# A change to a kernel

A Trainium2 kernel in raw Bass. Each change is traced through the code before it is run; then its result is given, and at the end why.

## The inputs

From the reference program:

~~~python
D_MODEL = 1024
BATCH = 1
SEQ = 512
DEPTH = 1
MEM_LEN = 256
HEAD_DIM = 64
ATTN_WIDTH = D_MODEL // 2
N_Q_HEADS = ATTN_WIDTH // HEAD_DIM
N_KV_HEADS = N_Q_HEADS // 4
Q_PER_KV = N_Q_HEADS // N_KV_HEADS
WINDOW = 128
BLOCK = 128
CONV_CH = D_MODEL // 4
CONV_WIDTH = 31
MEM_WIDTH = D_MODEL // 4
N_MEM_HEADS = MEM_WIDTH // HEAD_DIM
MIX_WIDTH = ATTN_WIDTH + CONV_CH + MEM_WIDTH
ROPE_THETA = 500000.0
ROPE_DIM = HEAD_DIM // 4
D_FF = 256 * math.ceil(8 * D_MODEL / 3 / 256)
EPS = 1e-6
Q_COLS = N_Q_HEADS * HEAD_DIM
KV_COLS = N_KV_HEADS * HEAD_DIM
GLU_COLS = 2 * CONV_CH
MQ_COLS = N_MEM_HEADS * HEAD_DIM
IN_COLS = Q_COLS + 2 * KV_COLS + GLU_COLS + MQ_COLS
SPLITS = [Q_COLS, Q_COLS + KV_COLS, Q_COLS + 2 * KV_COLS, Q_COLS + 2 * KV_COLS + GLU_COLS]
DEPTH_2 = 2
N_MIXERS = 2
N_HEADS = 16
N_KV_HEADS_2 = 4
GROUP = N_HEADS // N_KV_HEADS_2
IDX_HEADS = 8
IDX_DIM = 64
TOPK_MAX = 256
Q_BLOCK = 128
ROPE_THETA_2 = 10000.0
CONV_WIDTH_2 = 3
NORM_EPS = 1e-6
def setup_inputs(seed=0):
    out = dict(first_inputs(seed))
    for name, value in second_inputs(seed + 1).items():
        if name != "x":
            out[name + "_2"] = value
    return out
def setup_inputs(seed=0):
    import zlib
    import numpy as np
    out = dict(_drawn_inputs(seed))
    spreads = {}
    factors = {'g_q': 7.972,
     'g_k': 7.877,
     'sinks': 64.0,
     'b_dw': 3.859,
     'g_conv_ln': 2.918,
     'b_conv_ln': 8.0,
     'g_mem': 8.0,
     'g_mq': 8.0,
     'g_mk': 8.0,
     'norm1_g_2': 4.602,
     'norm2_g_2': 7.299,
     'attn_q_norm_g_2': 8.0,
     'attn_k_norm_g_2': 8.0,
     'idx_k_ln_g_2': 8.0,
     'idx_k_ln_b_2': 8.0}
    for name, (base, spread) in spreads.items():
        noise = np.random.default_rng([zlib.crc32(name.encode()), seed]).standard_normal(out[name].shape)
        drawn = base * np.exp(spread * noise) if base else spread * noise
        out[name] = __import__('jax').numpy.asarray(drawn.astype(out[name].dtype))
    for name, factor in factors.items():
        out[name] = (out[name] * factor).astype(out[name].dtype)
    return out
~~~

## The kernel

This version passes the check below. Parts that the changes do not touch are left out, as marked.

~~~python
from contextlib import ExitStack
import math
import numpy as np
import concourse.bass as bass
from concourse import mybir
ALU = mybir.AluOpType
ACT = mybir.ActivationFunctionType
F32 = mybir.dt.float32
F32R = mybir.dt.float32r
BF16 = mybir.dt.bfloat16
I32 = mybir.dt.int32
AX_X = mybir.AxisListType.X
P = 128
T = 512
D = 1024
KC = D // P
FF = 2816
FC = FF // P
M = 256
TT = T // P
MT = M // P
HD = 64
HV = HD + 1
RING = 4
LEAD = 3
WT = KC * P
DOWN_CUTS = (0, 6, 12, 17, 22)
UP_JOBS = 2 * FC
DOWN_JOBS = 4 * KC
ADA = 512
ADA_STEPS = 2 * 6 * D // ADA
ADA_PER_FFN = 8
# ... lines 33 to 62 left out
        self.sem, self.keys, self.given = sem, list(keys), 0
# ... lines 64 to 69 left out
def build(nc, A, out):
    ctx = ExitStack()
    with ctx:
        def sem(name):
            return ctx.enter_context(nc.semaphore(name))
        def keep(name, cols, dt=F32):
            return ctx.enter_context(nc.sbuf_tensor(name, [P, cols], dt))
        x = keep("x", KC * T)
        h_hi = keep("h_hi", KC * T, F32R)
        h_lo = keep("h_lo", KC * T, F32R)
        w_raw = keep("w_raw", RING * WT)
        w_hi = keep("w_hi", RING * WT, F32R)
        w_lo = keep("w_lo", RING * WT, F32R)
        tmp = keep("tmp", 4 * T)
        ssum = keep("ssum", T)
        ada_raw = keep("ada_raw", 2 * 2 * ADA)
        ada_sum = keep("ada_sum", ADA)
        ps = ctx.enter_context(nc.psum_tensor("ps", [P, 8 * T], F32))
        def stage_memory(wanted):
            with ExitStack() as s:
                return [s.enter_context(nc.sbuf_tensor(n, [P, c], dt)) for n, c, dt in wanted]
        hid_hi, hid_lo = stage_memory([("hid_hi", FC * T, F32R), ("hid_lo", FC * T, F32R)])
# ... lines 92 to 99 left out
        _, outA_lo, outA_hi = stage_memory([("under_outA", 4 * P, F32), ("outA_lo", KC * T, F32R), ("outA_hi", KC * T, F32R)])
        (matsB, _, qB, kB, vB, qi, ki, _, dmask, score, relu, pB, pTB, qnB, hsB, hrB, ropB, kraw,
         ident16B, mask16B, qscB, qnsB, osbB) = \
            stage_memory([
# ... lines 104 to 106 left out
                ("pTB", 4 * T, F32), ("qnB", 2 * T, F32), ("hsB", 2 * T, F32), ("hrB", T, F32), ("ropB", 2 * T, F32),
                ("kraw", T, F32), ("ident16B", P, BF16), ("mask16B", 2 * P, BF16), ("qscB", 64, F32), ("qnsB", 64, F32),
# ... lines 109 to 114 stand in the diff
        keep("stage_room", 2 * FC * T)
        ones = keep("ones", P)
        cols = keep("cols", NCOLS)
        modc = keep("modc", 2 * 6 * KC)
# ... lines 119 to 126 left out
        small = keep("small", 4 * 12)
        top8 = keep("top8", 8)
        shifted = keep("shifted", 8)
        qstd = keep("qstd", 8 * 8)
# ... lines 131 to 136 stand in the diff
        tab_one, tab_two, tab_sin, tab_cos = (ada_raw[:, n * T:(n + 1) * T] for n in range(4))
        def bank(n):
            return ps[:, n * T:(n + 1) * T]
        def chunk(t, k, width=T):
            return t[:, k * width:(k + 1) * width]
# ... lines 142 to 144 left out
        def f32(ap):
            return ap.bitcast(F32)
# ... lines 147 to 151 left out
        TILES_A = ["g0", "a0", "kA", "g1", "a1", "vA", "qA0", "qA1", "qA2", "qA3", "mq0", "mq1",
                   "mk0", "mk1", "mv0", "mv1"]
        TILES_B = ["ki", "wi", "qi0", "qi1", "qi2", "qi3", "vB0", "vB1", "kB0", "kB1"] + [f"qB{t}" for t in range(8)]
        first_job, at = {}, 0
# ... lines 156 to 167 left out
        w_in = [sem(f"w_in{s}") for s in range(RING)]
        w_hi_done = sem("w_hi_done")
        w_lo_done = sem("w_lo_done")
        job_done = sem("job_done")
        silu_done = sem("silu_done")
        hid_done = sem("hid_done")
        hid_hi_done = sem("hid_hi_done")
        hid_lo_done = sem("hid_lo_done")
# ... lines 176 to 206 left out
        y_lo_done = sem("y_lo_done")
        out_done = sem("out_done")
# ... lines 209 to 214 stand in the diff
        SPREAD_AT = {n: (0, 2) if n else (1, 0) for n in RAW}
        SHIFTED = range(3, 7)
        def ada_from(n):
            return 2 if n == 0 else 1
# ... lines 219 to 408 left out
        def after(eng, marks, key):
            eng.wait_ge(marks.sem, marks.value[key])
# ... lines 411 to 416 stand in the diff
            def load(first, i, step, src):
                slot, width = first % RING, src.shape[-1]
                sp.wait_ge(w_lo_done, i * step + (first + 1))
                sp.dma_start(w_raw[:, slot * WT:slot * WT + width], src).then_inc(w_in[slot], 16)
# ... lines 421 to 424 left out
            def ffn(n):
                J = first_job[f"ffn{n}"]
                if n:
                    for s in range(4):
                        up_tile(n, 0, s)
# ... lines 430 to 436 stand in the diff
                             .rearrange("a p n -> (a p) n"))
            def project(stage, count):
                J = first_job[stage]
                with sp.Fori(0, count // 4) as i:
                    for s in range(4):
                        load(J + s, i, 4, tile_of(WEIGHTS[stage], i * 4 + s))
            sp.dma_start(cols[:, :], A["cols"]).then_inc(consts_in, 16)
# ... lines 444 to 451 left out
            def swap_halves(t):
# ... lines 453 to 464 left out
                half = 8 if t in TILES_A else HD // 2
# ... lines 466 to 494 left out
        def _(pool):
# ... lines 496 to 518 left out
            def split(first):
                slot = first % RING
                pool.wait_ge(w_hi_done, first + 1)
                pool.wait_ge(w_lo_done, first + RING)
                for half in range(2):
                    at = slot * WT + half * WT // 2
                    low = pool.tensor_tensor(w_lo[:, at:at + WT // 2], w_raw[:, at:at + WT // 2],
                                             f32(w_hi[:, at:at + WT // 2]), ALU.subtract)
                low.then_inc(w_lo_done, 1)
# ... lines 528 to 608 left out
        def _(pe):
# ... lines 610 to 622 left out
            def moving(k, lo=0, width=T):
                return h_hi[:, k * T + lo:k * T + lo + width], h_lo[:, k * T + lo:k * T + lo + width]
# ... lines 625 to 640 left out
            def first_two(js, n, pairs=1):
# ... lines 642 to 649 left out
                for pair in range(pairs):
                    last = pair == pairs - 1
# ... lines 652 to 666 left out
            def ffn(n):
                J = first_job[f"ffn{n}"]
                N = 2 * n
                def up(i, first=False, normed_first=None):
                    if first:
                        first_two(J, N, RAW_PAIRS.get(N, 1))
                    if normed_first == 0:
                        pe.wait_ge(hid_done, i * 2 + (n * FC + 1))
                        take(J + 1, i)
                        for k in range(KC):
                            pe.wait_ge(h_lo_done, N * KC + k + 1)
                            for s in range(2):
                                mm = product(None, bank(s), [(weights(J + s, k), moving(k))], k == 0, k == KC - 1)
                                if k == KC - 1:
                                    mm.then_inc(job_done, 1)
                    for s in range(2 * RAW_PAIRS.get(N, 1) if first else 2 if normed_first == 0 else 0, 4):
                        if s % 2 == 0:
                            pe.wait_ge(hid_done, i * 2 + (n * FC + s // 2 + 1))
                        take(J + s, i)
# ... lines 686 to 695 stand in the diff
                        take(js, i, 8)
                        c0, c1 = DOWN_CUTS[part], DOWN_CUTS[part + 1]
                        product(None, bank(4 + tile),
                                [(weights(js, c - c0), (chunk(hid_hi, c), chunk(hid_lo, c))) for c in range(c0, c1)],
                                part == 0, part == 3).then_inc(job_done, 1)
# ... lines 701 to 709 stand in the diff
                with pe.Fori(0, KC // 4) as i:
                    for s in range(4):
# ... lines 712 to 747 left out
            def tile_job(tiles, stage, m, n_norm, between):
# ... lines 749 to 752 left out
                dest = tile_bank(t)
# ... lines 754 to 1036 left out
            def valuesB(pair):
                _, j, b = pair
# ... lines 1039 to 1066 left out
        def _(act):
            def split(first, i, step):
                slot = first % RING
                act.wait_ge(w_in[slot], i * (16 * step // RING) + 16 * (first // RING + 1))
                act.wait_ge(job_done, i * step + (first + 1))
                act.activation(chunk(w_hi, slot, WT), chunk(w_raw, slot, WT), ACT.Copy).then_inc(w_hi_done, 1)
            def lead(first, i=0, step=4):
                if first + LEAD < JOBS or step > 4:
                    split(first + LEAD, i, step)
# ... lines 1076 to 1083 left out
            def norm(n, shift):
# ... lines 1085 to 1093 left out
                if n == 0:
                    for early in range(RING, RING + 2):
                        split(RAW[n] + early, 0, 4)
                for k in range(KC):
                    act.wait_ge(normed, KC * n + k + 1)
                    if k < KC - 1:
# ... lines 1100 to 1106 stand in the diff
                        act.activation(ada_sum[:, :], ada_sum[:, :], ACT.Silu).then_inc(silu_done, 1)
            def tables(which, sign):
                after(act, g_misc, (which, "clamp"))
                act.activation(tab_sin, tab_one, ACT.Sin, scale=sign).then_inc(a_misc.at((which, "sin")), 1)
                act.activation(tab_two, tab_one, ACT.Abs).then_inc(a_misc.at((which, "abs")), 1)
                after(act, a_misc, (which, "abs"))
                act.activation(tab_cos, tab_two, ACT.Sin, bias=tiny[:, 1:2], scale=-1.0)\
                    .then_inc(a_misc.at((which, "cos")), 1)
# ... lines 1115 to 1121 stand in the diff
                                lead(J + 3, i)
                        elif not (first and s == 0):
# ... lines 1124 to 1129 stand in the diff
                            act.wait_ge(gate_scaled, n + 2 if n else u + 1)
                            if n < 2:
                                act.activation(chunk(tmp, u), chunk(tmp, u), ACT.Silu).then_inc(silu_done, 1)
                            else:
                                act.activation(chunk(tmp, u), chunk(tmp, u), ACT.Silu, bias=shift_out(2 * n, 0))\
                                    .then_inc(silu_done, 1)
                        elif s % 2 == 0:
                            act.wait_ge(job_done, i * 4 + (J + s + 1 + RING))
                            act.wait_ge(hid_done, i * 2 + (F + 1))
                            act.activation(chunk(tmp, u), bank(s), ACT.Silu).then_inc(silu_done, 1)
                        else:
# ... lines 1141 to 1156 stand in the diff
                    tables(("tabA", "tabB")[n], col(("sign_a", "sign_b")[n]))
                if n < 3:
# ... lines 1159 to 1165 stand in the diff
                J = first_job[stage]
                with act.Fori(0, KC // 4) as i:
# ... lines 1168 to 1205 left out
            def query_std(which, count):
                mine = [QUERIES[which == "B"].index(t) for t in TURNED_SQUARES if t[1] == which]
                first, last = 2 * TT * mine[0], 2 * TT * (mine[-1] + 1)
# ... lines 1209 to 1213 left out
                act.activation(qstd[:, last:count], bank(4 if which == "B" else 7)[:, last:count], ACT.Sqrt, bias=tiny[:, 0:1],
                               scale=1.0 / HD).then_inc(a_misc.at("std" + which), 1)
# ... lines 1216 to 1414 left out
        def _(dve):
            def split(first, i=0, step=4):
                slot = first % RING
                dve.wait_ge(w_hi_done, i * step + (first + 1))
                dve.tensor_tensor(chunk(w_lo, slot, WT), chunk(w_raw, slot, WT), f32(chunk(w_hi, slot, WT)),
                                  ALU.subtract).then_inc(w_lo_done, 1)
            def lead(first, i=0, step=4):
                if first + LEAD < JOBS or step > 4:
                    split(first + LEAD, i, step)
# ... lines 1424 to 1431 left out
            def update_x(r, j, b, gates, job, i, step):
                dve.wait_ge(job_done, i * step + (job + 1 + RING))
                here = x[:, bass.ds(j * T, T)]
                dve.scalar_tensor_tensor(here, bank(b), gates[:, bass.ds(j, 1)], here, ALU.mult, ALU.add)\
                    .then_inc(x_done, 1)
# ... lines 1437 to 1441 left out
            def shift_through(n, q):
                job, acc = RAW[n] + q, shift_sum(n, q)
# ... lines 1444 to 1453 left out
            def norm(n, gain, shift):
# ... lines 1455 to 1464 left out
                rstd, ring = bank(6), 3
                if n == 0:
                    ring = 2
                    dve.tensor_copy(ssum[:, :], rstd).then_inc(rstd_kept, 1)
                    dve.wait_ge(rstd_kept, 1)
                    dve.wait_ge(job_done, 2 + RING)
                    dve.tensor_tensor(ada_sum[:, :], bank(0), ssum[:, :], ALU.mult).then_inc(gate_scaled, 1)
                    dve.tensor_tensor(chunk(tmp, 2), bank(1), ssum[:, :], ALU.mult).then_inc(up_scaled, 1)
                for k in range(KC + 1):
# ... lines 1474 to 1480 stand in the diff
                        dve.wait_ge(silu_done, 1)
# ... lines 1482 to 1488 stand in the diff
                    dve.tensor_copy(ssum[:, :], rstd).then_inc(rstd_kept, 1)
                    dve.wait_ge(rstd_kept, n + 1)
                if n in SHIFTED:
                    after(dve, p_misc, f"shift{n}")
                    for s in range(2):
                        width = shift_sum(n, s).shape[-1]
# ... lines 1495 to 1500 stand in the diff
                                         col(g, 0, KC), ALU.add, ALU.mult).then_inc(d_misc.at(f"geff{n}"), 1)
            def ffn(n, gain, shift, gates, next_gain=None):
                norm(2 * n, gain, shift)
# ... lines 1504 to 1526 left out
                def ada_total(a):
                    dve.wait_ge(ada_back_in, a * 64 + 64)
                    dve.tensor_reduce(ada_four[:, :], ada_back.rearrange("p (b q) -> p q b", q=4), AX_X, ALU.add)\
                        .then_inc(ada_four_done, 1)
# ... lines 1531 to 1544 stand in the diff
                            if totals and s == 3:
                                ada_total(i + (n * ADA_PER_FFN - ada_from(n) - 1))
# ... lines 1547 to 1568 left out
                        elif s % 2:
                            dve.wait_ge(job_done, i * 4 + (J + s + 1 + RING))
                            dve.wait_ge(silu_done, i * 2 + (n * FC + u + 1))
                            dve.wait_ge(hid_lo_done, i * 2 + (n * FC + u + 1))
                            dve.tensor_tensor(chunk(tmp, 2 + u), chunk(tmp, u), bank(s), ALU.mult)\
                                .then_inc(hid_done, 1)
# ... lines 1575 to 1587 stand in the diff
                                sum_x(2 * n + 1, i * 2 + t, t)
                            if next_gain is not None:
# ... lines 1590 to 1596 stand in the diff
                    up(ada_from(n), True)
# ... lines 1598 to 1605 stand in the diff
                    gains(2 * n - 2, f"n1_{n - 1}", 6 * n - 5, 12 * n)
                    gains(2 * n - 1, f"n2_{n - 1}", 6 * n - 2, 12 * n)
# ... lines 1608 to 1614 stand in the diff
                J = first_job[stage]
                clear_sum(r)
                for i in range(KC // 4):
                    for s in range(4):
                        if stage == "outC" or i * 4 + s + LEAD >= KC:
                            if i * 4 + s + LEAD == KC:
                                dve.wait_ge(w_lo_done, J + KC + RING)
# ... lines 1622 to 1667 left out
            def pair_max(pair, qns):
                n, q = keys_of(pair), query_column(pair)
                top_, shift = small2(0, pair), small2(1, pair)
# ... lines 1671 to 1693 left out
            def keep_turned(pair, pT, width):
                X = PAIRS.index(pair)
# ... lines 1696 to 2014 left out
    for n, (gate, up, down, l) in enumerate(ffns):
# ... lines 2016 to 2053 left out
~~~

## The check

Each version is built for the chip and then run in the instruction-level simulator with its race detector on. The run must end, and the outputs must be finite and agree with the reference within bounds. A version can fail by a data race, a semaphore race, a deadlock, NaN or inf, wrong values, a read of memory that it has not written, or a refusal by the build. The simulator fills memory that was never written with NaN and refuses most reads of bytes that still belong to an earlier tile.

## Change 1, to the kernel above

~~~diff
--- before.py
+++ after.py
@@ -109,6 +109,9 @@
                 ("osbB", 4 * P, F32)])
         _, ada_turned = stage_memory([("under_turned", 42 * T, F32), ("ada_turned", ADA, F32)])
         _, raw2_hi, raw2_lo = stage_memory([("under_raw2", 28 * T, F32), ("raw2_hi", KC * T, F32R), ("raw2_lo", KC * T, F32R)])
+        _, t_hi, t_lo = stage_memory([("under_t", 6 * T, F32), ("t_hi", 8 * T, F32R), ("t_lo", 8 * T, F32R)])
+        _, hid_whole = stage_memory([("under_hid", FC * T, F32), ("hid_whole", FC * T, F32)])
+        _, t_sum, h_whole = stage_memory([("under_sums", (FC + 10) * T, F32), ("t_sum", 4 * T, F32), ("h_whole", KC * T, F32)])
         zc, _, c_sb, tap, y_hi, y_lo = stage_memory([
             ("zc", 2 * (PAD_B + T), F32), ("roomC", 508, F32), ("c_sb", 2 * T, F32), ("tap", 2 * T, F32), ("y_hi", KC * T, F32R),
             ("y_lo", KC * T, F32R)])
@@ -131,6 +134,7 @@
         qinv = keep("qinv", 8 * 8)
         wi = keep("wi", TT * 8)
         spare = keep("spare", 1)
+        shift_gap = keep("shift_gap", KC // 2)
         ada_four = keep("ada_four", ADA // P)
         ada_room = nc.dram_tensor("ada_room", (P, 4 * TT), F32).ap()
         ada_part, ada_back = wi[:, 0:4 * TT], wi[:, 4 * TT:8 * TT]
@@ -209,6 +213,19 @@
         swaps_cleared = sem("swaps_cleared")
         pos_in = sem("pos_in")
         prep = sem("prep")
+        t_sum_done = sem("t_sum_done")
+        t_hi_done = sem("t_hi_done")
+        t_lo_done = sem("t_lo_done")
+        shift_gap_done = sem("shift_gap_done")
+        w_sum_done = sem("w_sum_done")
+        first_hi_done = sem("first_hi_done")
+        first_lo_done = sem("first_lo_done")
+        third_hi_done = sem("third_hi_done")
+        third_lo_done = sem("third_lo_done")
+        part_done = sem("part_done")
+        part_kept = sem("part_kept")
+        up_sum_done = sem("up_sum_done")
+        gate_sum_done = sem("gate_sum_done")
         RAW = {n: first_job[stage] for n, stage in enumerate(("ffn0", "mixA", "ffn1", "mixB", "ffn2", "mixC", "ffn3"))}
         RAW_PAIRS = {n: 2 if n == 0 else 1 for n in RAW}
         TOTAL_AT = {n: (0, 1) if n else (0, KC - 2) for n in RAW}
@@ -411,6 +428,54 @@
         def after_nth(eng, marks, n):
             if n >= 0:
                 eng.wait_ge(marks.sem, n + 1)
+        HT = T // 2
+        HW = WT // 2
+        UNIT0 = 4
+        UNITS = FC - UNIT0
+        SEVEN = (3,)
+        PART = {"A11": 1, "A12": 2, "S2": 3, "S1": 4, "S3": 5}
+        KEPT = {"A11": 1, "S2": 2, "S1": 3, "S3": 4}
+        W_SUM = {"S3": 1, "S1": 2, "S2": 3, "S4": 4}
+        def unit_job(n, u):
+            return first_job[f"ffn{n}"] + 2 * u
+        def nth_unit(n, u):
+            return UNITS * SEVEN.index(n) + u - UNIT0
+        def half_of(n, name):
+            slot = {"A11": 0, "A12": 0, "S3": 1, "S2": 2, "S4": 2, "S1": 3, "A22": 3}[name]
+            at = ((first_job[f"ffn{n}"] + slot) % RING) * WT
+            return at + (HW if name in ("A12", "S4", "A22") else 0)
+        def raw_half(n, u, which):
+            slot = (unit_job(n, u) + which // 2) % RING
+            return w_raw[:, slot * WT + (which % 2) * HW:slot * WT + (which % 2 + 1) * HW]
+        def raw_arrived(eng, n, u, i, which):
+            job = unit_job(n, u) + which
+            eng.wait_ge(w_in[job % RING], i * 16 + 16 * (job // RING + 1))
+        def unit_bank(u, what):
+            at = (4 if u % 2 == 0 else 0) + "aebc".index(what)
+            return ps[:, at * T:at * T + HT]
+        def two_banks(at):
+            return ps[:, at * T:(at + 2) * T].rearrange("p (h t) -> p h t", h=2)[:, :, 0:HT]
+        def up_banks(u):
+            return two_banks(4 if u % 2 == 0 else 0)
+        def gate_banks(u):
+            return two_banks(6 if u % 2 == 0 else 2)
+        def gate_sum(u):
+            return chunk(tmp, u % 2)
+        def kept_part(u, name):
+            if name in ("A11", "S2"):
+                at = (u % 2) * T + (HT if name == "S2" else 0)
+            else:
+                at = 2 * T + (HT if name == "S1" else 0)
+            return tmp[:, at:at + HT]
+        def sum_room(n):
+            return ada_raw[:, 0:HW]
+        def t_place(t, k):
+            return t[:, k * WT:(k + 1) * WT]
+        def t_room(k, f=None):
+            at = (k % 2) * WT
+            return t_sum[:, at:at + WT] if f is None else t_sum[:, at + f * HT:at + (f + 1) * HT]
+        def fresh(n, k, ring):
+            return chunk(h_whole, k) if n % 2 == 0 and n // 2 in SEVEN else chunk(tmp, k % ring)
         block = ctx.enter_context(nc.Block())
         @block.sync
         def _(sp):
@@ -430,7 +495,10 @@
                 with sp.Fori(1, FC // 2) as i:
                     for s in range(4):
                         up_tile(n, i, s)
-                with sp.Fori(0, KC) as j:
+                if n in SEVEN:
+                    for s in range(8):
+                        load(J + UP_JOBS + s, 0, 4, A[f"down{n}"][s % 2, :, DOWN_CUTS[s // 2] * P:DOWN_CUTS[s // 2 + 1] * P])
+                with sp.Fori(2 if n in SEVEN else 0, KC) as j:
                     for s in range(4):
                         load(J + UP_JOBS + s, j, 4,
                              A[f"down{n}"][bass.ds(j, 1), :, DOWN_CUTS[s] * P:DOWN_CUTS[s + 1] * P]
@@ -686,10 +754,46 @@
                         ready = (lambda k: pe.wait_ge(h_lo_done, N * KC + k + 1)) if s == normed_first else None
                         product(ready, bank(s), [(weights(J + s, k), moving(k)) for k in range(KC)], True, True)\
                             .then_inc(job_done, 1)
-                def down(i):
+                def half_product(dest, name, moving_of, first, last):
+                    at = half_of(n, name)
+                    for c in range(KC // 2):
+                        cut = slice(at + c * P, at + (c + 1) * P)
+                        m_hi, m_lo = moving_of(c)
+                        pe.matmul(dest, w_hi[:, cut], m_hi, start=first and c == 0, stop=False, skip_group_check=not first)
+                        pe.matmul(dest, w_hi[:, cut], m_lo, start=False, stop=False, skip_group_check=not first)
+                        mm = pe.matmul(dest, w_lo[:, cut], m_hi, start=False, stop=c == KC // 2 - 1, skip_group_check=not first)
+                    return mm
+                def t_moving(f):
+                    return lambda k: (t_hi[:, k * WT + f * HT:k * WT + (f + 1) * HT],
+                                      t_lo[:, k * WT + f * HT:k * WT + (f + 1) * HT])
+                def h_moving(row, half):
+                    return lambda k: moving(row * (KC // 2) + k, half * HT, HT)
+                def unit(i, e):
+                    u = UNIT0 + e
+                    m, F, g = nth_unit(n, u), n * FC + u, unit_job(n, u)
+                    a, b, c = (unit_bank(u, what) for what in "abc")
+                    pe.wait_ge(hid_done, i * 2 + (F + 1))
+                    pe.wait_ge(first_lo_done, i * 2 + (m + 1))
+                    half_product(a, "A11", h_moving(0, 0), True, False).then_inc(part_done, 1)
+                    half_product(b, "A12", h_moving(1, 0), True, True).then_inc(part_done, 1)
+                    pe.wait_ge(w_lo_done, i * 4 + (g + 1 + RING))
+                    pe.wait_ge(part_kept, i * 8 + (4 * m + KEPT["A11"]))
+                    half_product(a, "S2", t_moving(1), False, False).then_inc(part_done, 1)
+                    pe.wait_ge(w_lo_done, i * 4 + (g + 2 + RING))
+                    half_product(c, "S1", t_moving(0), True, False).then_inc(part_done, 1)
+                    pe.wait_ge(third_lo_done, i * 2 + (m + 1))
+                    pe.wait_ge(part_kept, i * 8 + (4 * m + KEPT["S2"]))
+                    half_product(a, "S3", t_moving(2), False, False).then_inc(part_done, 1)
+                    pe.wait_ge(part_kept, i * 8 + (4 * m + KEPT["S1"]))
+                    half_product(c, "S4", h_moving(1, 1), False, True).then_inc(job_done, 1)
+                    pe.wait_ge(part_kept, i * 8 + (4 * m + KEPT["S3"]))
+                    half_product(a, "A22", t_moving(3), False, True).then_inc(job_done, 1)
+                def down(i, by_parts=False):
                     for s in range(8):
-                        tile, part = s // 4, s % 4
+                        tile, part = (s % 2, s // 2) if by_parts else (s // 4, s % 4)
                         js = J + UP_JOBS + s
+                        if by_parts and s == 0:
+                            pe.wait_ge(hid_done, n * FC + FC - 2 + 3)
                         pe.wait_ge(hid_lo_done, n * FC + DOWN_CUTS[part + 1] + 2)
                         if part == 0:
                             pe.wait_ge(x_done, i * 2 + (8 * (2 * n + 1) + tile - 1))
@@ -701,9 +805,17 @@
                 up(0, True, 2)
                 if n == 0:
                     up(1, False, 0)
-                with pe.Fori(2 if n == 0 else 1, FC // 2) as i:
-                    up(i)
-                with pe.Fori(0, KC // 2) as i:
+                if n in SEVEN:
+                    up(1)
+                    pe.wait_ge(t_lo_done, KC // 2 * (SEVEN.index(n) + 1))
+                    with pe.Fori(0, UNITS // 2) as i:
+                        for e in range(2):
+                            unit(i, e)
+                    down(0, True)
+                else:
+                    with pe.Fori(2 if n == 0 else 1, FC // 2) as i:
+                        up(i)
+                with pe.Fori(1 if n in SEVEN else 0, KC // 2) as i:
                     down(i)
             def project(stage, r, ready_sem, ready, hi, lo):
                 J = first_job[stage]
@@ -1100,7 +1212,7 @@
                         act.wait_ge(raw_read, (KC - 1) * n + k + 1)
                     else:
                         act.wait_ge(job_done, RAW[n] + 2 * RAW_PAIRS[n] + RING)
-                    act.activation(chunk(h_hi, k), chunk(tmp, k % (2 if n == 0 else 3)), ACT.Identity, bias=shift[:, k:k + 1])\
+                    act.activation(chunk(h_hi, k), fresh(n, k, 2 if n == 0 else 3), ACT.Identity, bias=shift[:, k:k + 1])\
                         .then_inc(h_hi_done, 1)
                     if n == 0 and k == 1:
                         act.wait_ge(gate_scaled, 1)
@@ -1115,7 +1227,7 @@
             def ffn(n, shift, next_gain=None):
                 norm(2 * n, shift)
                 J = first_job[f"ffn{n}"]
-                def up(i, first=False):
+                def up(i, first=False, others=False):
                     for s in range(4):
                         if first and n == 0:
                             if s == 0:
@@ -1124,6 +1236,8 @@
                             lead(J + s, i)
                         u = s // 2
                         F = n * FC + u
+                        if others and s >= 2:
+                            t_high(s - 2)
                         if first and s == 0 and n == 0:
                             pass
                         elif first and s % 2 == 0 and u < RAW_PAIRS.get(2 * n, 0):
@@ -1141,16 +1255,117 @@
                             act.wait_ge(hid_done, i * 2 + (F + 3))
                             act.activation(hid_hi[:, bass.ds(i * (2 * T) + u * T, T)], chunk(tmp, 2 + u), ACT.Copy)\
                                 .then_inc(hid_hi_done, 1)
-                def down(i, last):
+                def hidden_high(u, i=0):
+                    act.wait_ge(hid_done, i * 2 + (n * FC + u + 3))
+                    act.activation(hid_hi[:, bass.ds(i * (2 * T) + u * T, T)],
+                                   (hid_whole if u >= UNIT0 else tmp)[:, (u if u >= UNIT0 else 2 + u % 2) * T:
+                                                                      (u + 1 if u >= UNIT0 else 3 + u % 2) * T], ACT.Copy)\
+                        .then_inc(hid_hi_done, 1)
+                def gate_silu(u):
+                    act.wait_ge(job_done, unit_job(n, u) + 1 + RING)
+                    act.wait_ge(hid_done, n * FC + u + 1)
+                    act.activation(chunk(tmp, u % 2), bank(2 * (u % 2)), ACT.Silu).then_inc(silu_done, 1)
+                def t_high(k):
+                    act.wait_ge(t_sum_done, 4 * (KC // 2 * SEVEN.index(n) + k + 1))
+                    act.activation(t_place(t_hi, k), t_room(k), ACT.Copy, scale=-1.0).then_inc(t_hi_done, 1)
+                def first_high_of(u, i, e):
+                    raw_arrived(act, n, u, i * 2, 0)
+                    if u == UNIT0 and e is None:
+                        act.wait_ge(job_done, unit_job(n, u) + 1)
+                    else:
+                        act.wait_ge(part_done, i * 10 + (5 * nth_unit(n, u - 1) + PART["A12"]))
+                    at = half_of(n, "A11")
+                    act.activation(w_hi[:, at:at + WT], w_raw[:, (unit_job(n, u) % RING) * WT:(unit_job(n, u) % RING + 1) * WT],
+                                   ACT.Copy).then_inc(first_hi_done, 1)
+                def third_high_of(u, i, e):
+                    act.wait_ge(w_sum_done, i * 8 + (4 * nth_unit(n, u) + W_SUM["S3"]))
+                    if u == UNIT0 and e is None:
+                        act.wait_ge(job_done, unit_job(n, u) + 2)
+                    else:
+                        act.wait_ge(part_done, i * 10 + (5 * nth_unit(n, u - 1) + PART["S3"]))
+                    at = half_of(n, "S3")
+                    act.activation(w_hi[:, at:at + HW], sum_room(n), ACT.Copy).then_inc(third_hi_done, 1)
+                def second_high_of(u, i, which):
+                    act.wait_ge(w_sum_done, i * 8 + (4 * nth_unit(n, u) + W_SUM[("S4", "S1")[which]]))
+                    act.wait_ge(job_done, i * 4 + (unit_job(n, u - 1) + 1 + which + RING))
+                    at, slot = half_of(n, ("S2", "S1")[which]), (unit_job(n, u) + which) % RING
+                    act.activation(w_hi[:, at:at + WT], w_raw[:, slot * WT:(slot + 1) * WT], ACT.Copy).then_inc(w_hi_done, 1)
+                def keep_part(i, u, name):
+                    m = nth_unit(n, u)
+                    act.wait_ge(part_done, i * 10 + (5 * m + PART[name]))
+                    if name == "A11":
+                        act.wait_ge(hid_done, i * 2 + (n * FC + u + 1))
+                    if name == "S1":
+                        act.wait_ge(hid_done, i * 2 + (n * FC + u + 2))
+                    act.activation(kept_part(u, name), unit_bank(u, "c" if name == "S1" else "a"), ACT.Copy)\
+                        .then_inc(part_kept, 1)
+                def unit(i, e, last=False):
+                    u = UNIT0 + e
+                    v = u + 1
+                    keep_part(i, u, "A11")
+                    if last:
+                        hidden_high(UNIT0)
+                        early_down(0)
+                    else:
+                        first_high_of(v, i, e)
+                    keep_part(i, u, "S2")
+                    keep_part(i, u, "S1")
+                    keep_part(i, u, "S3")
+                    if last:
+                        early_down(1)
+                        early_down(2)
+                    else:
+                        third_high_of(v, i, e)
+                        second_high_of(v, i, 0)
+                    act.wait_ge(gate_sum_done, i * 2 + (nth_unit(n, u) + 1))
+                    act.activation(gate_sum(u), gate_sum(u), ACT.Silu).then_inc(silu_done, 1)
+                    if not last:
+                        second_high_of(v, i, 1)
+                def early_down(s):
+                    job, m = J + UP_JOBS + s, nth_unit(n, FC - 1)
+                    slot = job % RING
+                    act.wait_ge(w_in[slot], 16 * (job // RING + 1))
+                    if s < 2:
+                        act.wait_ge(part_done, 5 * m + PART[("A12", "S3")[s]])
+                    else:
+                        act.wait_ge(job_done, job + 1)
+                    act.activation(chunk(w_hi, slot, WT), chunk(w_raw, slot, WT), ACT.Copy).then_inc(w_hi_done, 1)
+                def units():
+                    up(0, True, others=True)
+                    lead(J + 4)
+                    t_high(2)
+                    gate_silu(2)
+                    t_high(3)
+                    first_high_of(UNIT0, 0, None)
+                    hidden_high(2)
+                    third_high_of(UNIT0, 0, None)
+                    gate_silu(3)
+                    second_high_of(UNIT0, 0, 0)
+                    hidden_high(3)
+                    second_high_of(UNIT0, 0, 1)
+                    with act.Fori(0, UNITS // 2 - 1) as i:
+                        for e in range(2):
+                            unit(i, e)
+                    unit(UNITS // 2 - 1, 0)
+                    unit(UNITS // 2 - 1, 1, last=True)
+                def down(i, last, by_parts=False):
                     for s in range(8):
                         if not (last and s >= 8 - LEAD):
                             split(J + UP_JOBS + s + LEAD, i, 8)
+                        if by_parts and s < 4:
+                            for u in range(UNIT0 + 1 if s == 0 else UNIT0 + 2 + 4 * s, UNIT0 + 6 + 4 * s):
+                                if (s, u) == (0, UNIT0 + 1):
+                                    act.wait_ge(job_done, J + UP_JOBS + RING)
+                                hidden_high(u)
                         if s % 4 == 3 and n < 3:
                             square_x(2 * n + 1, i * 2 + s // 4, s // 4)
                             raw_high(i * 2 + s // 4, next_gain)
-                up(0, True)
-                with act.Fori(1, FC // 2) as i:
-                    up(i)
+                if n in SEVEN:
+                    units()
+                else:
+                    up(0, True)
+                    with act.Fori(1, FC // 2) as i:
+                        up(i)
                 if n in (1, 2):
                     after(act, d_misc, f"geff{2 * n - 1}")
                 if n < 2:
@@ -1159,7 +1374,8 @@
                     with act.Fori(0, KC // 2) as i:
                         down(i, False)
                 else:
-                    with act.Fori(0, KC // 2 - 1) as i:
+                    down(0, False, by_parts=True)
+                    with act.Fori(1, KC // 2 - 1) as i:
                         down(i, False)
                     down(KC // 2 - 1, True)
             def project(stage, r, next_gain):
@@ -1474,7 +1690,7 @@
                     if k < KC:
                         if k >= ring:
                             dve.wait_ge(h_lo_done, KC * n + k - ring + 1)
-                        dve.scalar_tensor_tensor(chunk(tmp, k % ring), chunk(x, k), gain[:, k:k + 1], rstd,
+                        dve.scalar_tensor_tensor(fresh(n, k, ring), chunk(x, k), gain[:, k:k + 1], rstd,
                                                  ALU.mult, ALU.mult).then_inc(normed, 1)
                     if n == 0 and k == 3:
                         dve.wait_ge(up_scaled, 1)
@@ -1482,7 +1698,7 @@
                         dve.tensor_tensor(chunk(tmp, 2), ada_sum[:, :], chunk(tmp, 2), ALU.mult).then_inc(hid_done, 1)
                     if k:
                         dve.wait_ge(h_hi_done, KC * n + k)
-                        dve.scalar_tensor_tensor(chunk(h_lo, k - 1), chunk(tmp, (k - 1) % ring), shift[:, k - 1:k],
+                        dve.scalar_tensor_tensor(chunk(h_lo, k - 1), fresh(n, k - 1, ring), shift[:, k - 1:k],
                                                  f32(chunk(h_hi, k - 1)), ALU.add, ALU.subtract)\
                             .then_inc(h_lo_done, 1)
                 if n:
@@ -1495,6 +1711,10 @@
                         copied = dve.tensor_copy(shift_out(n, s)[0:width, :],
                                                  bank(7)[0:width, 8 + 2 * (n - 3) + s:9 + 2 * (n - 3) + s])
                     copied.then_inc(d_misc.at(f"shift{n}"), 1)
+                if n % 2 == 0 and n // 2 in SEVEN:
+                    dve.tensor_tensor(shift_gap[:, :], shift[:, 0:KC // 2], shift[:, KC // 2:KC], ALU.subtract)\
+                        .then_inc(shift_gap_done, 1)
+                    dve.wait_ge(shift_gap_done, SEVEN.index(n // 2) + 1)
             def gains(n, g, scale_at, need):
                 dve.wait_ge(ada_done, need + 1)
                 dve.scalar_tensor_tensor(geff[:, n * KC:(n + 1) * KC], modc[:, scale_at * KC:(scale_at + 1) * KC], 1.0,
@@ -1531,14 +1751,20 @@
                     dve.wait_ge(ada_four_done, a + 1)
                     dve.tensor_tensor(modc[:, bass.ds(a * 4, 4)], ada_four[:, :],
                                       cols[:, bass.ds(a * 4 + COLS["ada_b"][0], 4)], ALU.add).then_inc(ada_done, 1)
-                def up(i, modulation, first=False, totals=False):
+                def up(i, modulation, first=False, totals=False, others=False):
                     for s in range(4):
+                        if others and s == 2:
+                            t_sums(0)
                         if first and n == 0:
                             if s == 0:
                                 lead(J + 3, i)
                         elif not (first and s == 0):
                             lead(J + s, i)
                         u = s // 2
+                        if others and s >= 2:
+                            t_low(s - 2)
+                            if s == 2:
+                                t_sums(1)
                         if modulation:
                             for k in range(2 * s, 2 * s + 2):
                                 modulate(i + (n * ADA_PER_FFN - ada_from(n)), k)
@@ -1575,13 +1801,130 @@
                             hidden_low(i, u)
                     if modulation:
                         ada_partial(i + (n * ADA_PER_FFN - ada_from(n)))
-                def down(i, last):
+                def t_sums(k):
+                    first, near, far = 4 * (KC // 2 * SEVEN.index(n) + k), chunk(h_whole, k), chunk(h_whole, k + KC // 2)
+                    low, up_shift = slice(0, HT), shift[:, k + KC // 2:k + KC // 2 + 1]
+                    high = slice(HT, T)
+                    dve.tensor_tensor(t_room(k, 0), near[:, high], near[:, low], ALU.subtract).then_inc(t_sum_done, 1)
+                    dve.scalar_tensor_tensor(t_room(k, 2), near[:, high], shift_gap[:, k:k + 1], far[:, high],
+                                             ALU.add, ALU.subtract).then_inc(t_sum_done, 1)
+                    dve.wait_ge(t_sum_done, first + 1)
+                    dve.scalar_tensor_tensor(t_room(k, 1), far[:, high], up_shift, t_room(k, 0),
+                                             ALU.add, ALU.subtract).then_inc(t_sum_done, 1)
+                    dve.wait_ge(t_sum_done, first + 3)
+                    dve.scalar_tensor_tensor(t_room(k, 3), far[:, low], up_shift, t_room(k, 1),
+                                             ALU.add, ALU.subtract).then_inc(t_sum_done, 1)
+                def t_low(k):
+                    dve.wait_ge(t_hi_done, KC // 2 * SEVEN.index(n) + k + 1)
+                    dve.scalar_tensor_tensor(t_place(t_lo, k), t_room(k), -1.0, f32(t_place(t_hi, k)),
+                                             ALU.mult, ALU.subtract).then_inc(t_lo_done, 1)
+                def third_sum(u, i):
+                    raw_arrived(dve, n, u, i * 2, 0)
+                    raw_arrived(dve, n, u, i * 2, 1)
+                    dve.tensor_tensor(sum_room(n), raw_half(n, u, 0), raw_half(n, u, 2), ALU.add).then_inc(w_sum_done, 1)
+                def first_sum(u, i):
+                    dve.wait_ge(w_sum_done, i * 8 + (4 * nth_unit(n, u) + W_SUM["S3"]))
+                    dve.tensor_tensor(raw_half(n, u, 2), raw_half(n, u, 2), raw_half(n, u, 3), ALU.add).then_inc(w_sum_done, 1)
+                def second_sum(u, i):
+                    dve.wait_ge(first_lo_done, i * 2 + (nth_unit(n, u) + 1))
+                    dve.wait_ge(w_sum_done, i * 8 + (4 * nth_unit(n, u) + W_SUM["S1"]))
+                    dve.tensor_tensor(raw_half(n, u, 0), raw_half(n, u, 0), raw_half(n, u, 2), ALU.add).then_inc(w_sum_done, 1)
+                def fourth_sum(u, i):
+                    dve.wait_ge(w_sum_done, i * 8 + (4 * nth_unit(n, u) + W_SUM["S2"]))
+                    dve.tensor_tensor(raw_half(n, u, 1), raw_half(n, u, 1), raw_half(n, u, 0), ALU.add).then_inc(w_sum_done, 1)
+                def first_low_of(u, i):
+                    at, slot = half_of(n, "A11"), unit_job(n, u) % RING
+                    dve.wait_ge(first_hi_done, i * 2 + (nth_unit(n, u) + 1))
+                    dve.tensor_tensor(w_lo[:, at:at + WT], chunk(w_raw, slot, WT), f32(w_hi[:, at:at + WT]),
+                                      ALU.subtract).then_inc(first_lo_done, 1)
+                def third_low_of(u, i):
+                    at = half_of(n, "S3")
+                    dve.wait_ge(third_hi_done, i * 2 + (nth_unit(n, u) + 1))
+                    dve.tensor_tensor(w_lo[:, at:at + HW], sum_room(n), f32(w_hi[:, at:at + HW]),
+                                      ALU.subtract).then_inc(third_lo_done, 1)
+                def second_low_of(u, i, which):
+                    at, slot = half_of(n, ("S2", "S1")[which]), (unit_job(n, u) + which) % RING
+                    dve.wait_ge(w_hi_done, i * 4 + (unit_job(n, u) + which + 1))
+                    dve.tensor_tensor(w_lo[:, at:at + WT], chunk(w_raw, slot, WT), f32(w_hi[:, at:at + WT]),
+                                      ALU.subtract).then_inc(w_lo_done, 1)
+                def up_and_gate(u):
+                    dve.wait_ge(job_done, unit_job(n, u) + 2 + RING)
+                    dve.wait_ge(silu_done, n * FC + u + 1)
+                    dve.wait_ge(hid_lo_done, n * FC + u + 1)
+                    dve.tensor_tensor(chunk(tmp, 2 + u % 2), chunk(tmp, u % 2), bank(2 * (u % 2) + 1), ALU.mult)\
+                        .then_inc(hid_done, 1)
+                def whole_low(u):
+                    dve.wait_ge(hid_hi_done, n * FC + u + 1)
+                    here = chunk(hid_whole if u >= UNIT0 else tmp, u if u >= UNIT0 else 2 + u % 2)
+                    dve.tensor_tensor(chunk(hid_lo, u), here, f32(chunk(hid_hi, u)), ALU.subtract).then_inc(hid_lo_done, 1)
+                def unit(i, e, last=False):
+                    u = UNIT0 + e
+                    v, m = u + 1, nth_unit(n, u)
+                    if last:
+                        whole_low(UNIT0)
+                        split(J + UP_JOBS)
+                    else:
+                        third_sum(v, i)
+                        first_sum(v, i)
+                        first_low_of(v, i)
+                        second_sum(v, i)
+                        fourth_sum(v, i)
+                    dve.wait_ge(part_kept, i * 8 + (4 * m + KEPT["S3"]))
+                    dve.tensor_tensor(unit_bank(u, "e"), kept_part(u, "S3"), kept_part(u, "S1"), ALU.add).then_inc(up_sum_done, 1)
+                    if last:
+                        split(J + UP_JOBS + 1)
+                    else:
+                        third_low_of(v, i)
+                    dve.wait_ge(job_done, i * 4 + (unit_job(n, u) + 1 + RING))
+                    both = gate_sum(u).rearrange("p (h t) -> p h t", h=2)
+                    dve.tensor_tensor(both, both, gate_banks(u), ALU.add).then_inc(gate_sum_done, 1)
+                    if last:
+                        split(J + UP_JOBS + 2)
+                    else:
+                        second_low_of(v, i, 0)
+                    dve.wait_ge(job_done, i * 4 + (unit_job(n, u) + 2 + RING))
+                    dve.wait_ge(silu_done, i * 2 + (n * FC + u + 1))
+                    dve.wait_ge(up_sum_done, i * 2 + (m + 1))
+                    dve.scalar_tensor_tensor(hid_whole[:, bass.ds(i * (2 * T) + u * T, T)].rearrange("p (h t) -> p h t", h=2),
+                                             up_banks(u), -1.0, both, ALU.mult, ALU.mult).then_inc(hid_done, 1)
+                    if not last:
+                        second_low_of(v, i, 1)
+                def units():
+                    up(0, False, True, others=True)
+                    t_sums(2)
+                    lead(J + 4)
+                    t_low(2)
+                    t_sums(3)
+                    up_and_gate(2)
+                    whole_low(2)
+                    t_low(3)
+                    third_sum(UNIT0, 0)
+                    first_sum(UNIT0, 0)
+                    first_low_of(UNIT0, 0)
+                    second_sum(UNIT0, 0)
+                    fourth_sum(UNIT0, 0)
+                    third_low_of(UNIT0, 0)
+                    second_low_of(UNIT0, 0, 0)
+                    up_and_gate(3)
+                    whole_low(3)
+                    second_low_of(UNIT0, 0, 1)
+                    with dve.Fori(0, UNITS // 2 - 1) as i:
+                        for e in range(2):
+                            unit(i, e)
+                    unit(UNITS // 2 - 1, 0)
+                    unit(UNITS // 2 - 1, 1, last=True)
+                def down(i, last, by_parts=False):
                     for s in range(8):
                         if last and n in (1, 2) and 8 - LEAD <= s < 10 - LEAD:
                             shift_through(2 * n + 1, s - (8 - LEAD))
                         if not (last and (n != 2 and s >= 8 - LEAD or s == 7)):
                             split(J + UP_JOBS + s + LEAD, i, 8)
-                        if s % 4 == 3:
+                        if by_parts and s < 4:
+                            for u in range(UNIT0 + 1 if s == 0 else UNIT0 + 2 + 4 * s, UNIT0 + 6 + 4 * s):
+                                whole_low(u)
+                        if by_parts and s >= 6:
+                            update_x(2 * n + 1, s - 6, s - 2, gates, J + UP_JOBS + s, 0, 8)
+                        if s % 4 == 3 and not by_parts:
                             t = s // 4
                             update_x(2 * n + 1, i * 2 + t, 4 + t, gates, J + UP_JOBS + s, i, 8)
                             if n < 3:
@@ -1590,7 +1933,10 @@
                                 raw_low(2 * n + 1, i * 2 + t, next_gain)
                         if last and n == 2 and s == 7:
                             split(J + UP_JOBS + s + LEAD, i, 8)
-                up(0, False, True)
+                if n in SEVEN:
+                    units()
+                else:
+                    up(0, False, True)
                 if n == 0:
                     up(1, False)
                 if n < 3:
@@ -1598,8 +1944,8 @@
                     with dve.Fori(ada_from(n) + 1, ada_from(n) + ADA_PER_FFN) as i:
                         up(i, True, totals=True)
                     dve.wait_ge(ada_part_done, (n + 1) * ADA_PER_FFN)
-                with dve.Fori(ada_from(n) + ADA_PER_FFN if n < 3 else 1, FC // 2) as i:
-                    up(i, False)
+                    with dve.Fori(ada_from(n) + ADA_PER_FFN, FC // 2) as i:
+                        up(i, False)
                 if n < 3:
                     ada_total((n + 1) * ADA_PER_FFN - 1)
                 if n in (1, 2):
@@ -1608,7 +1954,9 @@
                     after(dve, d_misc, f"geff{2 * n - 1}")
                 if n < 3:
                     clear_sum(2 * n + 1)
-                with dve.Fori(0, KC // 2 - 1) as i:
+                if n in SEVEN:
+                    down(0, False, by_parts=True)
+                with dve.Fori(1 if n in SEVEN else 0, KC // 2 - 1) as i:
                     down(i, False)
                 down(KC // 2 - 1, True)
             def project(stage, r, gates, next_gain):
~~~

### Trace

1. Hunks in order.
- Stage memory: t_hi, t_lo, hid_whole, t_sum and h_whole are views over the 44T room.
- shift_gap: 4 columns, 16 bytes per partition.
- Thirteen semaphores.
- Helpers: unit_job, half_of, raw_half, raw_arrived, unit banks, kept parts.
- SP: the first down loads of ffn 3 alternate tiles.
- PE: seven half products per unit on units 4 to 21; down by parts.
- ACT: rounds t, the weights and the hidden rows, and keeps partial sums.
- DVE: norm writes h_whole for n=6; it forms t sums, weight sums and low parts, gate and up results; down by parts.

2. Is the algebra right? DVE forms room0 = B12-B11, room2 = B12-B22, room1 = B22-room0, room3 = B21-room1. ACT's `scale=-1.0` and DVE's `-1.0` negate all four. The weight sums are A11+A21, A21+A22, A11+A21+A22, and A12 plus the last. Taking the up rows as negated, bank a ends as minus up on the left half and e as minus up on the right. Kept A11 plus b, and kept S2 plus c, give gate. The `-1.0` in the last `scalar_tensor_tensor` restores the sign. Shifts enter once through `shift_gap` and `up_shift`. The algebra holds.

3. Do the views collide? t_hi is 6T..14T, t_lo 14T..22T, hid_hi 0..22T, hid_lo and hid_whole 22T..44T, t_sum 32T..36T, h_whole 36T..44T. During the units only hid_hi 0..4 is written; chunk 5 waits `job_done, J + UP_JOBS + RING`, when t is dead. hid_whole chunk 10 (32T) comes long after `t_low(3)`. `whole_low` overwrites its own input at identical addresses, element for element. h_whole also overlies raw2_lo; whether ffn3's raw pair reads raw2 is in omitted lines, so that stays open.

4. Is a t room reused too soon? `t_sums(2)` rewrites room 0 after `t_low(0)`, which waited `t_hi_done` 1; `t_sums(3)` rewrites room 1 after `t_low(1)`. Both prior readers have been waited for.

5. PSUM banks. Unit 4 uses 4..7, unit 5 uses 0..3. The Trainium skill's page on PSUM makes any two engines on one bank and quadrant a collision. S2 into a waits for kept A11, S3 for kept S2, A22 for kept S3, and S4 into c for kept S1. DVE reads b and c after the S4 `job_done`, and a after the A22 one. PE re-enters a bank set under `hid_done, i*2 + (F+1)`, meaning unit u-2 is finished. These waits separate the engines. DVE's write of e is four-byte fp32, and each DVE instruction has at most one PSUM tensor input, so the operands are legal.

6. Weight slots. w_hi slot J holds A11|A12, J+1 holds S3, J+2 holds S2|S4, J+3 holds S1|A22. For unit 4, `first_high_of` waits `job_done` J+9, so job J+4 is done; `third_high_of` waits J+10, job J+5; `second_high_of` waits J+11 and J+12, jobs J+6 and J+7. Later it waits for part 2, part 5 and the two jobs of the unit before. No overwrite is early.

7. In-place sums on w_raw. `second_sum` waits `first_lo_done`, so A11 was split before half 0 changes. `fourth_sum` follows through W_SUM 3. ACT's second rounding waits for W_SUM 4 or 2. These are ordered.

8. Does the arrival wait count loads properly? `raw_arrived` contains
`eng.wait_ge(w_in[job % RING], i * 16 + 16 * (job // RING + 1))`,
and both callers, `first_high_of` and `third_sum`, pass `i * 2`. The added term is therefore 32i. One trip of `Fori(0, UNITS // 2 - 1)` covers two units, which are four jobs, with RING = 4. Each slot is loaded once per trip, adding 16 by `.then_inc(w_in[slot], 16)`. The ordinary split uses `i * (16 * step // RING)`, which is 16i for step 4. The rates disagree, 32 against 16.

9. By hand.
- Preparation, unit 4: i=0, job J+8, wait 16*((J+8)//4+1), exact.
- Trip 0, e=0: v=5, job J+10, exact.
- Trip 0, e=1: v=6, job J+12, exact.
- Trip 1, e=0: the actual next unit is 7, whose gate job is J+14, in the slot of J+10. Its load brings the semaphore to 16*((J+10)//4+2). The wait asks 16*((J+10)//4+1)+32 = 16*((J+10)//4+3), which is the arrival of job J+18.

10. Could job J+18 arrive without this wait passing? SP's `load` first does `sp.wait_ge(w_lo_done, i * step + (first + 1))`, so J+18 needs w_lo_done at J+19. PE's `w_lo_done, i*4 + (g+1+RING)` shows the count carries an offset of RING, so J+19 is the low split of J+14. In the unit phase only `second_low_of` raises w_lo_done, once per job. For J+14 that is `second_low_of(v, i, 0)`, later in the same DVE `unit(1, 0)` whose first act is `third_sum(v, i)`, the blocked wait. DVE stands before it, and ACT stands in `first_high_of(v, i, e)` on the same value. SP cannot load J+18. The cycle is closed: DVE waits for SP, and SP waits for DVE.

11. Can anything else lift that w_in? Each load raises only its slot by 16, and loads into this slot are J+10, J+14, J+18 in order. No other increment of w_in is printed, and the ordinary ffn path fixes the rate at 16 per four jobs. PE then starves at unit 7 on `first_lo_done`.

12. Remaining places, briefly. `unit_job(n, u-1)`, part_done `i * 10`, part_kept and w_sum_done `i * 8`, first and third counts `i * 2` all match two units per trip. Only the arrival wait is off. In `down`, `by_parts` takes jobs in the order tile s%2, cut s//2, as SP loads them; it is never reached.

13. Weighing. The over-counted wait in trip 1 is met on every schedule, since program order on DVE and the single-slot prefetch on SP fix it. The raw2 overlay of step 3 could only matter through unseen lines. The forecast is a hang in ffn 3, at the preparation of unit 7, with DVE, ACT, SP and PE all waiting.

Verdict before the run: it deadlocks (chance of passing: 4 in 100).

### Result

The version deadlocked.

~~~text
DeadlockException: Deadlock detected!
simulate(): machine quiescent with 29 timeline(s) still parked — deadlock:
  core 0 I-13098: parked on SemWait { wait: SyncWait { sync_type: semaphore, id: 110, ant_name: Some("w_in0"), wait_mode: sem_ge_reg, wait_value: None, wait_reg: Some("DVE_tmp_13095") }, receive_overhead_ns: 11 }
  core 0 I-13406: parked on SemWait { wait: SyncWait { sync_type: semaphore, id: 96, ant_name: Some("barrier_Pool_Activation_PE_DVE_SP_gather"), wait_mode: sem_ge_imm, wait_value: Some(4), wait_reg: None }, receive_overhead_ns: 8 }
  core 0 I-13444: parked on SemWait { wait: SyncWait { sync_type: semaphore, id: 115, ant_name: Some("w_lo_done"), wait_mode: sem_ge_reg, wait_value: None, wait_reg: Some("SP_tmp_664") }, receive_overhead_ns: 0 }
  core 0 I-6739: parked on SemWait { wait: SyncWait { sync_type: semaphore, id: 168, ant_name: Some("part_kept"), wait_mode: sem_ge_reg, wait_value: None, wait_reg: Some("PE_tmp_6736") }, receive_overhead_ns: 29 }
[cut]
~~~

## Trying a fix

Steps 8 to 11 found it: DVE's `w_in0` wait and SP's `w_lo_done` wait close the cycle. PE's `part_kept` shows it stopped in unit 6, before step 11's unit 7. The list is cut. The shared helper needs `i * 8`, because both callers pass `i * 2`.

~~~diff
--- before.py
+++ after.py
@@ -450,5 +450,5 @@
         def raw_arrived(eng, n, u, i, which):
             job = unit_job(n, u) + which
-            eng.wait_ge(w_in[job % RING], i * 16 + 16 * (job // RING + 1))
+            eng.wait_ge(w_in[job % RING], i * 8 + 16 * (job // RING + 1))
         def unit_bank(u, what):
             at = (4 if u % 2 == 0 else 0) + "aebc".index(what)
~~~

With `i * 2` passed in, the wait grows by 16 per trip, which is one load per slot, so trip 1 asks for job J+14 itself. The load needs only the low split of J+10, already made. New ground is the later trips, the last unit and the down by parts; their counts, slots and banks recount cleanly. Left-out lines, such as those using `raw2_lo`, remain the main risk. Chance of passing: 87 in 100.

The patched version passed the check.

The pass confirms the cause: the waits for arrival now match the loads, so ffn 3 gets through the later trips, the last unit and the down by parts in the simulator; the patched version was not run on a chip. The patch cures the fault in one line, adds no order beyond the load that is needed and gives up nothing of the change. All three calls use that helper, so no other place needs mending. The forecast's concern about `raw2_lo` guessed at left-out lines.

## Why change 1 failed

The rule that decides the case comes from the code: a wait must not need an increment that depends on code behind it. The arrival that trip 1 asks for needs a low split that DVE makes later in the same `unit`.

Before the change, ffn 3 took its weights by the ordinary split. That passes plain `i` and computes the rate from the step, so the wait and the loads grew alike.

A chip would hang too, by the same waits and counts in the code (not run).

The trace in hindsight. The trace's verdict was right, and by the real cause. Steps 8 to 10 decided it.

Step 11 is false in "PE then starves at unit 7 on `first_lo_done`". ACT stops in `first_high_of` before keeping S2 of unit 6, so PE halts inside unit 6, before S3.

Step 10's "only `second_low_of` raises w_lo_done" overlooks the `split` calls of the last unit, which stand behind the block and change nothing.

Step 2's negated up rows follow from the plus signs in the weight sums. Step 3 left the raw2 overlay to omitted lines; the patched version keeps it and passes, so it does not fail this check.

To carry over. When a helper that already scales a semaphore wait by the loop index is called with a scaled index, multiply out the growth per trip and compare it with the increments per trip. Trip 0 cannot show the error, so work trip 1.
